# A change to a kernel

A Trainium2 kernel in raw Bass. Each change is traced through the code before it is run; then its result is given, and at the end why.

## The inputs

From the reference program:

~~~python
D_MODEL = 1024
BATCH = 1
SEQ = 2048
DEPTH = 1
CHUNK = 64
ROPE_THETA = 10000.0
EPS = 1e-6
NEG_INF = -1e30
ATT_HEAD_DIM = 64
ATT_WIDTH = D_MODEL // 2
ATT_HEADS = ATT_WIDTH // ATT_HEAD_DIM
ATT_KV_HEADS = ATT_HEADS // 4
ATT_GROUP = ATT_HEADS // ATT_KV_HEADS
KV_WIDTH = ATT_KV_HEADS * ATT_HEAD_DIM
WINDOW = 128
WINDOW_CHUNKS = WINDOW // CHUNK
WIN_KEYS = WINDOW_CHUNKS * CHUNK
HGRN_WIDTH = D_MODEL - ATT_WIDTH
HGRN_EXPAND = 128
HGRN_HEADS = HGRN_WIDTH // HGRN_EXPAND
HGRN_HEAD_K = HGRN_EXPAND
HGRN_HEAD_V = HGRN_WIDTH // HGRN_HEADS
D_MIX = ATT_WIDTH + HGRN_WIDTH
_IN_SIZES = (ATT_WIDTH, KV_WIDTH, KV_WIDTH, ATT_WIDTH,
             HGRN_WIDTH, HGRN_WIDTH, HGRN_WIDTH, HGRN_WIDTH)
P_IN = int(sum(_IN_SIZES))
SPLIT_POINTS = tuple(int(v) for v in np.cumsum(_IN_SIZES)[:-1])
kernel_name = "hybrid_swa_sink_hgrn2_block"
_drawn_inputs = setup_inputs
def setup_inputs(seed: int = 0) -> dict:
    key = jax.random.key(seed)
    ks = jax.random.split(key, 8)
    x = jax.random.normal(ks[0], (BATCH, SEQ, D_MODEL), jnp.float32)
    w_norm_pre = 1.0 + 0.01 * jax.random.normal(ks[1], (DEPTH, D_MODEL), jnp.float32)
    w_in = jax.random.normal(ks[2], (DEPTH, D_MODEL, P_IN), jnp.float32) * D_MODEL ** -0.5
    attn_sinks = 0.5 * jax.random.normal(ks[3], (DEPTH, ATT_HEADS), jnp.float32)
    hgrn_lb = 0.1 * jax.random.normal(ks[4], (DEPTH + 1, HGRN_WIDTH), jnp.float32)
    hgrn_norm = 1.0 + 0.01 * jax.random.normal(ks[5], (DEPTH, HGRN_HEAD_V), jnp.float32)
    w_out = jax.random.normal(ks[6], (DEPTH, D_MIX, D_MODEL), jnp.float32) * D_MIX ** -0.5
    w_norm_post = 1.0 + 0.01 * jax.random.normal(ks[7], (DEPTH, D_MODEL), jnp.float32)
    return {"x": x, "w_norm_pre": w_norm_pre, "w_in": w_in, "attn_sinks": attn_sinks,
            "hgrn_lb": hgrn_lb, "hgrn_norm": hgrn_norm, "w_out": w_out,
            "w_norm_post": w_norm_post}
def setup_inputs(seed=0):
    import zlib
    import numpy as np
    out = dict(_drawn_inputs(seed))
    spreads = {}
    factors = {'w_norm_pre': 3.397, 'attn_sinks': 64.0, 'hgrn_norm': 37.797, 'w_norm_post': 46.243}
    for name, (base, spread) in spreads.items():
        noise = np.random.default_rng([zlib.crc32(name.encode()), seed]).standard_normal(out[name].shape)
        drawn = base * np.exp(spread * noise) if base else spread * noise
        out[name] = __import__('jax').numpy.asarray(drawn.astype(out[name].dtype))
    for name, factor in factors.items():
        out[name] = (out[name] * factor).astype(out[name].dtype)
    return out
~~~

## The kernel

This version passes the check below. Parts that the changes do not touch are left out, as marked.

~~~python
import math
from contextlib import ExitStack
import numpy as np
import concourse.bass as bass
from concourse import mybir
FP32 = mybir.dt.float32
FP32R = mybir.dt.float32r
INT32 = mybir.dt.int32
ALU = mybir.AluOpType
ACT = mybir.ActivationFunctionType
AX = mybir.AxisListType
P = 128
SEQ, D_MODEL = 2048, 1024
N = 512
TILES = SEQ // N
KT = D_MODEL // P
CHUNK = 64
CHUNKS = N // CHUNK
PAIRS = N // P
HEADS = 4
QT = 4
EPS = 1e-6
NEG_INF = -1e30
SCALE = 0.125
ROPE_THETA = 10000.0
K_TILE, V_TILE = 0, 1
# ... lines 27 to 29 left out
WT = OUT0 + KT
ROPE_TILES = [K_TILE] + [Q0 + j for j in range(QT)]
RAW_SLOTS = 4
SPLIT_SLOT = [s for r in (4, 4, 4, 4, 4, 4, 4, 3, 3) for s in range(r)]
SPLIT_SLOT = SPLIT_SLOT * (TILES - 1) + [w % 4 for w in range(WT)]
assert len(SPLIT_SLOT) == TILES * WT and OUT0 == 26
SCORES0 = Z0 + 2
PAIR0 = H0 + 3
XSQ = [s for s in range(PAIR0 + 3, OUT0) if (s - 1 - H0) % 4 != 0][:KT]
MIXA = {SCORES0 + CHUNKS + 3: (0, 1), SCORES0 + CHUNKS + 4: (2, 3)}
H_PARTS = {OUT0 + 1: (0, 1, 2), OUT0 + 2: (3, 4, 5), OUT0 + 3: (6, 7)}
XSUM = 2
V_TURN = 4
LAST = [(b, k) for ks in (range(KT - 2), range(KT - 2, KT)) for b in (0, 1) for k in ks] + [(b, k) for b in (2, 3) for k in range(KT)]
def forget(h):
    return H0 + 4 * h
def query(h):
    return H0 + 4 * h + 1
def value(h):
    return H0 + 4 * h + 2
def gate(h):
    return H0 + 4 * h + 3
def before(i):
    return next((j for j in range(i - 1, -1, -1) if SPLIT_SLOT[j] == SPLIT_SLOT[i]), None)
def split_at(s):
    return [w for w in (s + 2, s + 3) if w - s == (2 if w % WT in (0, 1, 2, 31, 32, 33) else 3)]
def splits(t, s):
    return [t * WT + w for w in split_at(s) if 2 < t * WT + w < FRESH]
LATE = 6
FRESH = WT + LATE
DVE_LOW = range(3, FRESH)
FIRST_SPLIT = 2
ENTRY = [(w, k - lag, part) for first, last in ((0, 4), (4, 6), (6, 8)) for w in (K_TILE, V_TILE)
         for k in range(first, last + 1) for lag, part in ((0, 0), (1, 1), (1, 2)) if first <= k - lag < last]
Y_POOL = (0, 2)
class Count:
    def __init__(self, sem, per_tile):
        self.sem, self.per_tile = sem, per_tile
    def start(self, engine):
        engine.sem_inc(self.sem, self.per_tile)
    def after(self, tile, i):
        assert -self.per_tile <= i < self.per_tile
        return tile * self.per_tile + (self.per_tile + i + 1)
def hybrid_block(nc, x, x_rows, weights, cos, sin, vectors, w_post, squares, out, kept):
    ctx = ExitStack()
    with ctx:
        def sb(name, shape, dt=FP32):
            return ctx.enter_context(nc.sbuf_tensor(name, [P] + shape, dt))
        def sem(name):
            return ctx.enter_context(nc.semaphore(name))
# ... lines 80 to 93 left out
        q_mid, k_mid = sb("q_mid", [N]), sb("k_mid", [N])
        v_r, z_r, h_mix = sb("v_r", [N]), sb("z_r", [N]), sb("h_mix", [N])
# ... lines 96 to 98 left out
        kv_tok = sb("kv_tok", [2, N])
# ... lines 100 to 104 left out
        ones_r = sb("ones_r", [P], FP32R)
        ones = ones_r[:, :].bitcast(FP32)
        sq_in = sb("sq_in", [2, P])
        ident = sq_in[:, 0, :]
# ... lines 109 to 122 left out
        o_sq, o_scale = v_r, v_r
        o_sq_hi, o_sq_lo = mix_hi[:, KT - 1, :], mix_lo[:, KT - 1, :]
# ... lines 125 to 128 left out
        bank = [ctx.enter_context(nc.psum_tensor(f"bank{i}", [P, N], FP32)) for i in range(4)]
        head_b = bank[3]
        score_b, turn_b = (ctx.enter_context(nc.psum_tensor(n, [P, 2, N], FP32)) for n in ("score_b", "turn_b"))
        sum_b, att_o, value_b = turn_b[:, 0, :], turn_b[:, 0, :], turn_b[:, 1, :]
        def acc(w):
            return bank[w % 3]
# ... lines 135 to 141 left out
        stored = [sem(f"stored{i}") for i in range(2)]
        def count(name, per_tile):
            return Count(sem(name), per_tile)
        tile_done = count("tile_done", WT - 2)
        x_summed, y_done, values_turned = count("x_summed", 1), count("y_done", 8), count("values_turned", 1)
        scored, turned, weighed = (count(n, PAIRS) for n in ("scored", "turned", "weighed"))
        k_turned, v_turned, a_done, u_done = (count(n, HEADS) for n in ("k_turned", "v_turned", "a_done", "u_done"))
        o_done, o_summed = count("o_done", HEADS), count("o_summed", HEADS)
        hi_split, swapped = count("hi_split", WT), count("swapped", len(ROPE_TILES))
        gate_ln, gate_sig = (count(n, QT + HEADS) for n in ("gate_ln", "gate_sig"))
        f_ln, f_sig, f_log, f_exp = (count(n, HEADS) for n in ("f_ln", "f_sig", "f_log", "f_exp"))
        p_exp, p_turned, v_win_ready = count("p_exp", PAIRS), count("p_turned", PAIRS), count("v_win_ready", 1)
        k_ready, v_ready, o_squared, o_rstd = (count(n, HEADS) for n in ("k_ready", "v_ready", "o_squared", "o_rstd"))
        mixa_hi, mixh_hi = count("mixa_hi", QT), count("mixh_hi", HEADS)
        x_squared, h_hi_done = count("x_squared", KT), count("h_hi_done", KT)
        y_squared, x_rstd, y_rstd = count("y_squared", 8), count("x_rstd", 1), count("y_rstd", 4)
        act_step = count("act_step", 2 * (QT + HEADS) + 2 * HEADS + HEADS + 1 + 4)
        tile_read = count("tile_read", OUT0)
        roped = count("roped", len(ROPE_TILES))
        gate_arg = count("gate_arg", QT + HEADS)
        f_gate, f_scan = count("f_gate", HEADS), count("f_scan", HEADS)
        a_masked, state_done, o_gated, head_mixed = (count(n, HEADS) for n in ("a_masked", "state_done", "o_gated", "head_mixed"))
        m_sub, p_inv, gated = (count(n, PAIRS) for n in ("m_sub", "p_inv", "gated"))
# ... lines 165 to 171 left out
        lo_split = count("lo_split", WT)
# ... lines 173 to 178 left out
        def loaded(sems, uses, tile, i, n=1):
            return (sems, tile * (16 * n * uses) + 16 * n * (i + 1))
        def wait_raw(engine, i):
            engine.wait_ge(w_loaded[i % RAW_SLOTS], 16 * (i // RAW_SLOTS + 1))
        def uses(slot, start, end):
            return SPLIT_SLOT[start:end].count(slot)
        def wait_saved(engine, i):
            slot = SPLIT_SLOT[i]
            engine.wait_ge(w_saved[slot], 32 * uses(slot, LATE, min(i, FRESH)))
        def wait_slot(engine, i):
            if before(i) is None:
                return
            tile, v = divmod(before(i), WT)
            if v in (OUT0 + 3, WT - 1):
                engine.wait_ge(y_done.sem, y_done.after(tile, 3 if v == OUT0 + 3 else 7))
            else:
                engine.wait_ge(tile_done.sem, tile_done.after(tile, v - (v > OUT0 + 3)))
        def wait_split(engine, tile, w):
            slot, i = SPLIT_SLOT[tile * WT + w], tile * WT + w
            if i < FRESH:
                engine.wait_ge(lo_split.sem, lo_split.after(tile, w))
            else:
                engine.wait_ge(w_ready[slot], 32 * uses(slot, FRESH, i + 1))
        def chunk(c, n=1):
            return slice(c * CHUNK, (c + n) * CHUNK)
        def by_pair(ap):
            return ap.rearrange("p (q n) -> p q n", q=PAIRS)
        def pair(p):
            return slice(p * P, (p + 1) * P)
        block = ctx.enter_context(nc.Block())
        @block.sync
        def _(sp):
            def load_x(tile, k):
                if k == 0:
                    sp.wait_ge(h_lo_done.sem, h_lo_done.after(tile - 1, -1))
                    sp.wait_ge(x_squared.sem, x_squared.after(tile - 1, -1))
                    sp.wait_ge(finished.sem, finished.after(tile - 2, -1))
                    sp.wait_ge(finished_pool.sem, finished_pool.after(tile - 2, -1))
                sp.dma_start(x_in[:, k:k + 2, :],
                             x[bass.ts(tile, P), k * N:(k + 2) * N].rearrange("p (k n) -> p k n", n=N)).then_inc(x_quarter[k // 2], 16)
            def load_raw(i):
                if i >= RAW_SLOTS:
                    sp.wait_ge(lo_split.sem, lo_split.after(0, 0) + i - RAW_SLOTS)
                w, slot = i % WT, i % RAW_SLOTS
                sp.dma_start(w_raw[:, slot, :, :],
                             weights[w * P:(w + 1) * P, :].rearrange("p (k m) -> p k m", k=KT)).then_inc(w_loaded[slot], 16)
            def save_split(i):
                w, slot = i % WT, SPLIT_SLOT[i]
                sp.wait_ge(lo_split.sem, lo_split.after(0, 0) + i)
                for part, rows in ((w_hi, kept[0]), (w_lo, kept[1])):
                    sp.dma_start(rows[w * P:(w + 1) * P, :].rearrange("p (k m) -> p k m", k=KT),
                                 part[:, slot, :, :].bitcast(FP32)).then_inc(w_saved[slot], 16)
            def load_split(tile, w):
                slot = SPLIT_SLOT[tile * WT + w]
                wait_slot(sp, tile * WT + w)
                wait_saved(sp, tile * WT + w)
                for part, rows in ((w_hi, kept[0]), (w_lo, kept[1])):
                    sp.dma_start(part[:, slot, :, :].bitcast(FP32),
                                 rows[w * P:(w + 1) * P, :].rearrange("p (k m) -> p k m", k=KT)).then_inc(w_ready[slot], 16)
            def load_tables(t):
                sp.wait_ge(roped.sem, roped.after(t - 1, -1))
                sp.dma_start(cos_t[:, :], cos[bass.ts(t, P), :]).then_inc(tables_loaded, 16)
                sp.dma_start(sin_t[:, :], sin[bass.ts(t, P), :]).then_inc(tables_loaded, 16)
            def load_residual(t, half):
                k = half * KT // 2
                if t + 1 < TILES:
                    sp.wait_ge(h_lo_done.sem, h_lo_done.after(t + 1, k + KT // 2 - 1))
                else:
                    sp.wait_ge(h_lo_done.sem, h_lo_done.after(t, -1))
                    sp.wait_ge(x_squared.sem, x_squared.after(t, -1))
                    sp.wait_ge(finished.sem, finished.after(t - 1, -1))
                    sp.wait_ge(finished_pool.sem, finished_pool.after(t - 1, -1))
                sp.dma_start(x_in[:, k:k + KT // 2, :].rearrange("p (b h) n -> p b (h n)", h=2),
                             x_rows[bass.ds(t * N + half * 2 * P, 2 * P), :].rearrange("(b p) f -> p b f", p=P)).then_inc(res_loaded, 16)
            sp.dma_start(vec[:, :], vectors).then_inc(vec_loaded, 16)
            sp.dma_start(x_in[:, 0, :], x[0:P, 0:N]).then_inc(x_head, 16)
# ... lines 255 to 284 left out
                sp.dma_start(out[bass.ds((TILES - 1) * N + b * P, P), cols[0] * N:(cols[-1] + 1) * N].rearrange("p (h n) -> p h n", n=N),
                              q_gate[:, 2 * b + cols[0]:2 * b + cols[-1] + 1, :]).then_inc(stored[b // 2], 16)
            sp.wait_ge(stored[0], 32 * (TILES + 1))
            sp.wait_ge(stored[1], 48 * TILES + 32)
        @block.tensor
        def _(pe):
            for c in (tile_done, x_summed, y_done, values_turned, scored, turned, weighed, k_turned, v_turned, a_done, u_done, o_done, o_summed):
                c.start(pe)
            def sum_x(tile):
                pe.wait_ge(y_read.sem, y_read.after(tile, -4))
                pe.wait_ge(x_added.sem, x_added.after(tile, KT - 2))
                pe.matmul(sum_b, ones, x_acc[:, :], start=True, stop=True).then_inc(x_summed.sem, 1)
            def products(t, w, m, last):
                k, part = m // 3, m % 3
                s = SPLIT_SLOT[t * WT + w]
                stationary, moving = ((w_hi, h_hi), (w_lo, h_hi), (w_hi, h_lo))[part]
                mm = pe.matmul(acc(w)[:, :], stationary[:, s, k, :], moving[:, k, :],
                               start=(m == 0), stop=(m == 3 * KT - 1), skip_group_check=True)
                if last:
                    mm.then_inc(tile_done.sem, 1)
            def out_product(t, half, k, b, part):
                w = OUT0 + 4 * half + k // 2
                mix, weight = ((mix_hi, w_hi), (mix_lo, w_hi), (mix_hi, w_lo))[part]
                mm = pe.matmul(y_bank[half][b][:, :], mix[:, k, b * P:(b + 1) * P],
                               weight[:, SPLIT_SLOT[t * WT + w], (k % 2) * 4:(k % 2) * 4 + 4, :].rearrange("p a m -> p (a m)"),
                               start=(k == 0 and part == 0), stop=(k == KT - 1 and part == 2), skip_group_check=True)
                if k == KT - 1 and part == 2:
                    mm.then_inc(y_done.sem, 1)
                return mm
            def scores(t, q):
                if q == 0:
                    pe.wait_ge(roped.sem, roped.after(t, QT))
                    pe.wait_ge(y_read.sem, y_read.after(t, -1))
                else:
                    pe.wait_ge(m_sub.sem, m_sub.after(t, q - 1))
                for odd in range(2):
                    for hp in range(2):
                        for g in range(2):
                            half = slice(64 * g, 64 * g + 64)
                            mm = pe.matmul(score_b[:, g, pair(2 * odd + hp)],
                                           queries[half, hp, 2 * q + odd, :, :].rearrange("p j n -> p (j n)"),
                                           k_slots[half, q:q + PAIRS + odd + 1:PAIRS + odd, :], start=True, stop=True)
                mm.then_inc(scored.sem, 1)
            def turn(t, q):
                pe.wait_ge(gated.sem, gated.after(t, q - 1))
                pe.wait_ge(p_normed.sem, p_normed.after(t, q))
                for b in range(8):
                    for j in range(2):
                        half = slice(64 * j, 64 * j + 64)
                        mm = pe.transpose(turn_b[:, j, chunk(b)], probs[half, b, :], ident[half, half])
                mm.then_inc(turned.sem, 1)
            def weigh(t, q):
                pe.wait_ge(p_turned.sem, p_turned.after(t, q))
                if q == 0:
                    pe.wait_ge(v_win_ready.sem, v_win_ready.after(t, 0))
                for odd in range(2):
                    for g in range(2):
                        i = 4 * g + 2 * odd
                        mm = pe.matmul(att_o[64 * g:64 * g + 64, 2 * P * odd:2 * P * (odd + 1)], v_win[:, 2 * q + odd, 64 * g:64 * g + 64],
                                       probs_t[:, i:i + 2, :].rearrange("p h n -> p (h n)"), start=True, stop=True)
                mm.then_inc(weighed.sem, 1)
            def turn_values(t):
                pe.wait_ge(tile_read.sem, tile_read.after(t, V_TILE))
                pe.wait_ge(y_read.sem, y_read.after(t, -2))
                for p in range(PAIRS):
                    mm = pe.transpose(value_b[:, pair(p)], v_t[:, pair(p)], ident)
                mm.then_inc(values_turned.sem, 1)
            def turn_keys(t, h):
                pe.wait_ge(k_mid_done.sem, k_mid_done.after(t, h))
                pe.wait_ge(o_rstd.sem, o_rstd.after(t, h - 1))
                for p in range(PAIRS):
                    mm = pe.transpose(head_b[:, pair(p)], k_mid[:, pair(p)], ident)
                mm.then_inc(k_turned.sem, 1)
            def turn_inputs(t, h):
                pe.wait_ge(k_ready.sem, k_ready.after(t, h))
                pe.wait_ge(tile_read.sem, tile_read.after(t, value(h)))
                for p in range(PAIRS):
                    mm = pe.transpose(head_b[:, pair(p)], v_r[:, pair(p)], ident)
                mm.then_inc(v_turned.sem, 1)
            def head_scores(t, h):
                pe.wait_ge(v_ready.sem, v_ready.after(t, h))
                for p in range(PAIRS):
                    mm = pe.matmul(head_b[:, pair(p)], k_mid[:, pair(p)], q_mid[:, pair(p)], start=True, stop=True)
                mm.then_inc(a_done.sem, 1)
            def head_states(t, h):
                pe.wait_ge(a_masked.sem, a_masked.after(t, h))
                for p in range(PAIRS):
                    mm = pe.matmul(head_b[:, pair(p)], kv_tok[:, 0, pair(p)], kv_tok[:, 1, pair(p)], start=True, stop=True)
                mm.then_inc(u_done.sem, 1)
            def head_out(t, h):
                pe.wait_ge(state_done.sem, state_done.after(t, h))
                for p in range(PAIRS):
                    pe.matmul(head_b[:, pair(p)], kv_tok[:, 1, pair(p)], a_t[:, pair(p)],
                              start=True, stop=False, skip_group_check=True)
                    mm = pe.matmul(head_b[:, pair(p)], read_state[:, p, :], q_mid[:, pair(p)],
                                   start=False, stop=True, skip_group_check=True)
                mm.then_inc(o_done.sem, 1)
            def head_sum(t, h):
                pe.wait_ge(o_low.sem, o_low.after(t, h))
                pe.wait_ge(o_gated.sem, o_gated.after(t, h))
                pe.matmul(head_b[:, :], ones_r[:, :], o_sq_hi, start=True, stop=False, skip_group_check=True)
                pe.matmul(head_b[:, :], ones_r[:, :], o_sq_lo, start=False, stop=True,
                          skip_group_check=True).then_inc(o_summed.sem, 1)
            def between(t, w, m):
                q, odd = divmod(w - SCORES0, 2)
                if w == XSUM and m == (0 if t else 8):
                    pe.wait_ge(stored[1], 32)
                    sum_x(t)
                if w == V_TURN and m == 12:
                    turn_values(t)
                if m == 4 and not odd:
                    if 0 <= q < PAIRS:
                        scores(t, q)
                    if 1 <= q <= PAIRS:
                        turn(t, q - 1)
                for h in range(HEADS):
                    if w == gate(h) and m == 4:
                        turn_keys(t, h)
                    if w == gate(h) and m == 10:
                        turn_inputs(t, h)
                    if w == gate(h) and m == 17:
                        head_scores(t, h)
                    if w == gate(h) + 1 and m == 8:
                        head_states(t, h)
                    if w == gate(h) + 2 and m == 12:
                        head_out(t, h)
                    if w == gate(h) + 3 and m == 20:
                        head_sum(t, h)
                if m == 17 and not odd and 1 <= q <= PAIRS:
                    weigh(t, q - 1)
            pe.wait_ge(dve_setup, 1)
            for i in range(8):
                pe.matmul(head_b[:, 0:P], ones, ones, start=True, stop=True)
            for t in range(TILES):
                if t == 0:
                    for w, k, part in ENTRY:
                        if k == 0 and part == 0:
                            pe.wait_ge(y_read.sem, y_read.after(0, (2, 3)[w] - 8))
                            pe.wait_ge(hi_split.sem, hi_split.after(0, w))
                        if k == 0 and part == 1:
                            wait_split(pe, 0, w)
# ... lines 426 to 430 left out
                for w in range(0 if t else V_TILE + 1, OUT0):
# ... lines 432 to 434 left out
                    else:
                        pe.wait_ge(tile_read.sem, tile_read.after(t, w - 3))
                    for m in range(3 * KT):
                        if w == 0 and m % 3 == 0:
                            pe.wait_ge(h_lo_done.sem, h_lo_done.after(t, m // 3))
                        between(t, w, m)
                        products(t, w, m, m == 3 * KT - 1)
                pe.wait_ge(mixa_lo.sem, mixa_lo.after(t, QT - 1))
                order = [(2 * w + i, b) for w in range(3) for b in range(4) for i in range(2)] + [(KT - 2, b) for b in range(4)]
                step = 3 * (KT - 1)
                for i, (k, b) in enumerate(order):
                    for part in range(3):
                        between(t, OUT0 + (3 * i + part) // step, (3 * i + part) % step)
                        if part == 0 and i % 8 == 0:
                            wait_split(pe, t, OUT0 + i // 8)
                        if part == 0 and k == 0 and b:
                            pe.wait_ge(tile_read.sem, tile_read.after(t, OUT0 - 4 + b))
                        if part == 0 and i % 8 == 0 and k == KT - 2:
                            pe.wait_ge(mixh_lo.sem, mixh_lo.after(t, HEADS - 2))
                        mm = out_product(t, 0, k, b, part)
                    if i % 8 == 7:
                        mm.then_inc(tile_done.sem, 1)
                pe.wait_ge(mixh_lo.sem, mixh_lo.after(t, HEADS - 1))
                for b in range(4):
                    for part in range(3):
                        mm = out_product(t, 0, KT - 1, b, part)
                if t + 1 < TILES:
                    for w in range(4):
# ... lines 463 to 467 left out
                        if w < 3:
                            mm.then_inc(tile_done.sem, 1)
                else:
                    for b, k in LAST:
                        if b == 0 and k % 2 == 0:
                            wait_split(pe, t, OUT0 + 4 + k // 2)
                        for part in range(3):
                            out_product(t, 1, k, b, part)
        @block.scalar
        def _(act):
            for c in (hi_split, swapped, gate_ln, gate_sig, f_ln, f_sig, f_log, f_exp, p_exp, p_turned, v_win_ready, k_ready, v_ready,
                      o_squared, o_rstd, mixa_hi, mixh_hi, x_squared, h_hi_done, y_squared, x_rstd, y_rstd, act_step):
                c.start(act)
            act.preload_act_table_set("natural_log_exp_and_others")
            for i in range(2):
                act.dma_start(sq_in[:, i, :], squares[:, i * P:(i + 1) * P]).then_inc(stored[1], 16)
            links = [0]
            def then(tile, instruction):
                instruction.then_inc(act_step.sem, 1)
                act.wait_ge(act_step.sem, act_step.after(tile, links[0]))
                links[0] += 1
            def split_hi(i):
                wait_slot(act, i)
                wait_saved(act, i)
                wait_raw(act, i)
                act.activation(w_hi[:, SPLIT_SLOT[i], :, :], w_raw[:, i % RAW_SLOTS, :, :], ACT.Copy).then_inc(hi_split.sem, 1)
            def log1p_exp(tile, src, dst):
                then(tile, act.activation(dst, src, ACT.Abs))
                then(tile, act.activation(dst, dst, ACT.Exp, scale=-1.0))
                return act.activation(dst, dst, ACT.Ln, bias=1.0)
            def gate_first(t, i):
                act.wait_ge(tile_read.sem, tile_read.after(t, Z0 + i if i < QT else gate(i - QT)))
                act.wait_ge(gate_done.sem, gate_done.after(t, i - 1))
                log1p_exp(t, g_b[:, :], g_a[:, :]).then_inc(gate_ln.sem, 1)
            def gate_second(t, i):
                act.wait_ge(gate_arg.sem, gate_arg.after(t, i))
                act.activation(g_a[:, :], g_a[:, :], ACT.Exp).then_inc(gate_sig.sem, 1)
            def exp_scores(t, q):
                act.wait_ge(m_sub.sem, m_sub.after(t, q))
                act.activation(sink_d[:, :], sink_d[:, :], ACT.Exp, scale=SCALE)
                act.activation(probs[:, :, :], probs[:, :, :], ACT.Exp, scale=SCALE).then_inc(p_exp.sem, 1)
            def rstd(tile, src, dst, width, bias=eps[:, :]):
                then(tile, act.activation(dst, src, ACT.Ln, scale=1.0 / width, bias=bias))
                return act.activation(dst, dst, ACT.Exp, scale=-0.5)
            def square_x(tile, k):
                act.wait_ge(x_quarter[k // 2], 16 * (tile + 1))
                if k:
                    act.wait_ge(x_added.sem, x_added.after(tile, k - 2))
                dst = x_acc if k == 0 else x_sq
                act.activation(dst[:, :], x_in[:, k, :], ACT.Square).then_inc(x_squared.sem, 1)
            def round_h(tile, k):
                act.activation(h_hi[:, k, :], x_in[:, k, :], ACT.Copy, scale=w_pre[:, k:k + 1]).then_inc(h_hi_done.sem, 1)
            def square_y(t, half, b):
                i = 4 * half + b
                act.wait_ge(y_done.sem, y_done.after(t, i))
                act.wait_ge(y_squared.sem, y_squared.after(t, i - 1))
                act.activation(f_c[:, :], y_bank[half][b][:, :], ACT.Square, accum_out=y_sq[:, i:i + 1]).then_inc(y_squared.sem, 1)
# ... lines 525 to 540 left out
            for t in range(TILES):
                links[0] = 0
                for s in range(WT):
# ... lines 544 to 546 left out
                    if s == XSUM:
                        act.wait_ge(x_summed.sem, x_summed.after(t, 0))
                        rstd(t, sum_b, x_scale[:, :], D_MODEL).then_inc(x_rstd.sem, 1)
                    for k in H_PARTS.get(s, ()) if t + 1 < TILES else ():
                        round_h(t + 1, k)
# ... lines 552 to 554 left out
                    if s - 1 in ROPE_TILES:
                        r = ROPE_TILES.index(s - 1)
                        dst = (f_b, f_d)[r % 2]
                        act.wait_ge(tile_done.sem, tile_done.after(t, s - 1))
                        act.wait_ge(roped.sem, roped.after(t, r - 2))
                        act.wait_ge(k_mid_done.sem, k_mid_done.after(t, -1))
                        for b in range(4):
                            copy = act.activation(dst[32 * b:32 * b + 32, :], acc(s - 1)[32 * (b ^ 1):32 * (b ^ 1) + 32, :], ACT.Copy)
                        copy.then_inc(swapped.sem, 1)
                    if z is not None:
                        gate_first(t, z)
                    if kind == 0:
                        act.wait_ge(tile_read.sem, tile_read.after(t, forget(h)))
                        log1p_exp(t, f_b[:, :], f_a[:, :]).then_inc(f_ln.sem, 1)
                    if kind == 1:
                        act.wait_ge(f_scan.sem, f_scan.after(t, h))
                        act.activation(f_b[:, :], f_c[:, :], ACT.Exp, scale=-1.0)
                        act.activation(to_mid[:, h % 2, :], g_mid[:, :], ACT.Exp)
                        act.activation(to_end[:, h % 2, :], by_pair(f_c[:, :])[:, :, P - 1], ACT.Exp)
                        act.activation(f_d[:, :], f_c[:, :], ACT.Exp).then_inc(f_exp.sem, 1)
                    if kind == 3:
                        gate_first(t, QT + h)
                    for head in range(HEADS):
                        if s == gate(head):
                            act.wait_ge(k_turned.sem, k_turned.after(t, head))
                            act.activation(kv_tok[:, 0, :], head_b[:, :], ACT.Copy).then_inc(k_ready.sem, 1)
                    if not odd and 1 <= q <= PAIRS:
                        act.wait_ge(turned.sem, turned.after(t, q - 1))
                        act.activation(probs_t[:, :, :].rearrange("p b (j n) -> p j b n", j=2),
                                       turn_b[:, :, :].rearrange("p j (b n) -> p j b n", b=8), ACT.Copy).then_inc(p_turned.sem, 1)
                    for head in range(HEADS):
                        if s == gate(head):
                            act.wait_ge(v_turned.sem, v_turned.after(t, head))
                            act.activation(kv_tok[:, 1, :], head_b[:, :], ACT.Copy).then_inc(v_ready.sem, 1)
                    if z is not None:
                        gate_second(t, z)
                    if kind == 0:
                        act.wait_ge(f_arg.sem, f_arg.after(t, h))
                        act.activation(f_a[:, :], f_a[:, :], ACT.Exp).then_inc(f_sig.sem, 1)
                    if kind == 3:
                        gate_second(t, QT + h)
                    for head in range(HEADS):
                        if s == gate(head) + 4:
                            act.wait_ge(head_mixed.sem, head_mixed.after(t, head))
                            act.activation(mix_hi[:, QT + head, :], h_mix[:, :], ACT.Copy).then_inc(mixh_hi.sem, 1)
                    for i in splits(t, s) if s != K_TILE + 1 else ():
                        split_hi(i)
                    if not odd and 0 <= q < PAIRS:
                        exp_scores(t, q)
                    if kind == 0:
                        act.wait_ge(f_gate.sem, f_gate.after(t, h))
                        act.activation(f_b[:, :], f_b[:, :], ACT.Ln).then_inc(f_log.sem, 1)
                    for head in range(HEADS):
                        if s == gate(head) + 2:
                            act.wait_ge(o_done.sem, o_done.after(t, head))
                            act.activation(o_sq_hi, head_b[:, :], ACT.Square)
                            act.activation(o_sq[:, :], head_b[:, :], ACT.Square).then_inc(o_squared.sem, 1)
                        if s == gate(head) + 3:
                            act.wait_ge(o_summed.sem, o_summed.after(t, head))
                            rstd(t, head_b[:, :], o_scale[:, :], P).then_inc(o_rstd.sem, 1)
                    if s == V_TURN + 1:
                        turned_v = by_pair(value_b)
                        act.wait_ge(values_turned.sem, values_turned.after(t, 0))
                        act.activation(v_win[0:64, 0::2, :], turned_v[0:64, :, :], ACT.Copy)
                        act.activation(v_win[64:128, 2::2, :], turned_v[64:128, 0:PAIRS - 1, :], ACT.Copy)
                        act.activation(v_win[:, 1::2, :], turned_v, ACT.Copy).then_inc(v_win_ready.sem, 1)
                    for j in MIXA.get(s, ()):
                        act.wait_ge(gated.sem, gated.after(t, PAIRS - 1))
                        act.activation(mix_hi[:, j, :], q_gate[:, QT + j, :], ACT.Copy).then_inc(mixa_hi.sem, 1)
                    if s in XSQ and t + 1 < TILES:
                        square_x(t + 1, XSQ.index(s))
# ... lines 626 to 628 left out
                for b in range(4):
# ... lines 630 to 632 left out
                    act.wait_ge(y_squared.sem, y_squared.after(t, 4 + b))
                    rstd(t, y_sq[:, 4 + b:5 + b], y_scale[:, b:b + 1], D_MODEL, y_bias[:, b:b + 1]).then_inc(y_rstd.sem, 1)
                if t + 1 < TILES:
                    for b, cols in ((0, (0, 1)), (1, (0, 1)), (2, (0, 1)), (3, (0,)), (3, (1,))):
# ... lines 637 to 649 left out
            def then(tile, instruction):
                instruction.then_inc(dve_step.sem, 1)
                dve.wait_ge(dve_step.sem, dve_step.after(tile, links[0]))
                links[0] += 1
            def low_h(tile, k):
                dve.wait_ge(h_hi_done.sem, h_hi_done.after(tile, k))
                dve.scalar_tensor_tensor(h_lo[:, k, :], x_in[:, k, :], w_pre[:, k:k + 1], h_hi[:, k, :],
                                         ALU.mult, ALU.subtract).then_inc(h_lo_done.sem, 1)
            def split_lo(i):
                dve.wait_ge(hi_split.sem, hi_split.after(0, 0) + i)
                if i in (DVE_LOW.start, DVE_LOW.stop):
                    dve.wait_ge(lo_split.sem, lo_split.after(0, 0) + i - 1)
                s = SPLIT_SLOT[i]
                dve.tensor_tensor(w_lo[:, s, :, :], w_raw[:, i % RAW_SLOTS, :, :], w_hi[:, s, :, :], ALU.subtract).then_inc(lo_split.sem, 1)
# ... lines 664 to 695 left out
            def per_chunk(ap):
                return ap.rearrange("p (c n) -> p c n", n=CHUNK)
# ... lines 698 to 716 left out
            def gate_scale(t, w, i):
                dve.wait_ge(tile_done.sem, tile_done.after(t, w))
                dve.wait_ge(gate_done.sem, gate_done.after(t, i - 1))
                dve.tensor_tensor(g_b[:, :], acc(w)[:, :], x_scale[:, :], ALU.mult).then_inc(tile_read.sem, 1)
            def gate_first(t, i):
                dve.wait_ge(gate_ln.sem, gate_ln.after(t, i))
                dve.scalar_tensor_tensor(g_a[:, :], g_b[:, :], 0.0, g_a[:, :], ALU.min, ALU.subtract).then_inc(gate_arg.sem, 1)
            def gate_second(t, i, dst):
                dve.wait_ge(gate_sig.sem, gate_sig.after(t, i))
                if i < QT:
                    dve.tensor_tensor(dst, g_b[:, :], g_a[:, :], ALU.mult).then_inc(gate_done.sem, 1)
                else:
                    dve.scalar_tensor_tensor(dst, g_b[:, :], w_head, g_a[:, :], ALU.mult, ALU.mult).then_inc(gate_done.sem, 1)
            def mask_head(t, h):
                dve.wait_ge(a_done.sem, a_done.after(t, h))
                dve.tensor_scalar(read_state[:, 0, :], carry[:, h, :], to_mid[:, h % 2, 0:1], None, ALU.mult)
                dve.copy_predicated(by_pair(a_t[:, :]), causal.unsqueeze(1).broadcast_to([P, PAIRS, P]),
                                    by_pair(head_b[:, :])).then_inc(a_masked.sem, 1)
# ... lines 735 to 748 left out
            def gate_head(t, h):
                dve.wait_ge(gate_done.sem, gate_done.after(t, QT + h))
                dve.wait_ge(o_squared.sem, o_squared.after(t, h))
                dve.tensor_tensor(h_mix[:, :], head_b[:, :], z_r[:, :], ALU.mult).then_inc(o_gated.sem, 1)
            def mix_head(t, h):
                dve.wait_ge(o_rstd.sem, o_rstd.after(t, h))
                dve.wait_ge(o_gated.sem, o_gated.after(t, h))
                dve.tensor_tensor(h_mix[:, :], h_mix[:, :], o_scale[:, :], ALU.mult).then_inc(head_mixed.sem, 1)
# ... lines 757 to 778 left out
            def softmax_sums(t, q):
                dve.wait_ge(p_exp.sem, p_exp.after(t, q))
                dve.wait_ge(p_normed.sem, p_normed.after(t, q - 1))
                then(t, dve.reduce_sum(s_sum[:, :], probs[:, :, :], axis=AX.X))
                then(t, dve.tensor_tensor(s_sum[:, :], s_sum[:, :], sink_d[:, :], ALU.add))
                dve.reciprocal(s_inv[:, :], s_sum[:, :]).then_inc(p_inv.sem, 1)
            def copy_y(t, half, b):
                dve.wait_ge(y_squared.sem, y_squared.after(t, 4 * half + b))
                dve.tensor_tensor(q_gate[:, 2 * b + half, :], y_bank[half][b][:, :], w_post_t[:, half, :], ALU.mult).then_inc(y_read.sem, 1)
# ... lines 788 to 886 left out
        def _(pool):
            for c in (lo_split, k_mid_done, o_low, p_normed, mixa_lo, mixh_lo, x_added,
                      y_scaled, finished_pool):
                c.start(pool)
            def split_lo(i):
                pool.wait_ge(hi_split.sem, hi_split.after(0, 0) + i)
                if i in (DVE_LOW.start, DVE_LOW.stop):
                    pool.wait_ge(lo_split.sem, lo_split.after(0, 0) + i - 1)
                s = SPLIT_SLOT[i]
                pool.tensor_tensor(w_lo[:, s, :, :], w_raw[:, i % RAW_SLOTS, :, :], w_hi[:, s, :, :], ALU.subtract).then_inc(lo_split.sem, 1)
            def norm_probs(t, q):
                pool.wait_ge(p_inv.sem, p_inv.after(t, q))
                pool.tensor_tensor(probs[:, :, :], probs[:, :, :], s_inv[:, :].unsqueeze(2).broadcast_to([P, 8, P]),
                                   ALU.mult).then_inc(p_normed.sem, 1)
            def add_x(tile, k):
                pool.wait_ge(x_squared.sem, x_squared.after(tile, k))
                pool.wait_ge(x_added.sem, x_added.after(tile, k - 2))
                pool.tensor_tensor(x_acc[:, :], x_acc[:, :], x_sq[:, :], ALU.add).then_inc(x_added.sem, 1)
            pool.memset(carry[:, :, :], 0.0)
            pool.memset(k_t[:, 0, PAIRS, :], 0.0)
            pool.memset(v_win[:, 0, :], 0.0)
            pool.memset(a_t[:, :], 0.0)
            pool.memset(probs[:, :, :].rearrange("p (g c h) m -> p g c h m", g=2, c=2)[:, :, 0, :, CHUNK:], NEG_INF).then_inc(pool_setup, 1)
            pool.wait_ge(lo_split.sem, lo_split.after(0, 2))
            for t in range(TILES):
                for s in range(WT):
                    q, odd = divmod(s - SCORES0, 2)
                    h_of, kind = divmod(s - 1 - H0, 4) if H0 < s <= OUT0 else (0, None)
                    if s - 1 in XSQ[1:] and t + 1 < TILES:
                        add_x(t + 1, XSQ.index(s - 1))
                    for j in MIXA.get(s - 1, ()):
                        pool.wait_ge(mixa_hi.sem, mixa_hi.after(t, j))
                        pool.tensor_tensor(mix_lo[:, j, :], q_gate[:, QT + j, :], mix_hi[:, j, :], ALU.subtract).then_inc(mixa_lo.sem, 1)
                    for h in range(HEADS):
                        if s == gate(h) + 3:
                            pool.wait_ge(o_squared.sem, o_squared.after(t, h))
                            pool.tensor_tensor(o_sq_lo, o_sq[:, :], o_sq_hi, ALU.subtract).then_inc(o_low.sem, 1)
                        if s == gate(h) + 5 and h < HEADS - 1:
                            pool.wait_ge(mixh_hi.sem, mixh_hi.after(t, h))
                            pool.tensor_tensor(mix_lo[:, QT + h, :], h_mix[:, :], mix_hi[:, QT + h, :],
                                               ALU.subtract).then_inc(mixh_lo.sem, 1)
                    if odd and 0 <= q < PAIRS:
                        norm_probs(t, q)
                    for i in splits(t, s):
                        if i not in DVE_LOW:
                            split_lo(i)
                    if kind == 1:
                        pool.wait_ge(f_exp.sem, f_exp.after(t, h_of))
                        pool.wait_ge(a_done.sem, a_done.after(t, h_of - 1))
                        pool.tensor_tensor(k_mid[:, :], f_a[:, :], f_b[:, :], ALU.mult).then_inc(k_mid_done.sem, 1)
                pool.wait_ge(y_read.sem, y_read.after(t, 3))
                pool.wait_ge(res_loaded, t * 32 + 32)
                for b in Y_POOL:
                    y = q_gate[:, 2 * b, :]
                    pool.wait_ge(y_rstd.sem, y_rstd.after(t, b))
                    pool.tensor_tensor(y, y, y_scale[:, b:b + 1].broadcast_to([P, N]), ALU.mult).then_inc(y_scaled.sem, 1)
                    pool.wait_ge(y_scaled.sem, y_scaled.after(t, b // 2))
                    pool.tensor_tensor(y, y, x_in[:, 2 * b, :], ALU.add).then_inc(finished_pool.sem, 1)
def weight_tiles(w_in, w_out):
    head = lambda start, j: slice(start + 64 * j, start + 64 * j + 64)
# ... lines 947 to 957 left out
def rope_tables():
    half = 32
    inv = np.float32(ROPE_THETA) ** (-np.arange(half, dtype=np.float32) / np.float32(half))
    angle = inv[:, None] * np.arange(SEQ, dtype=np.float32)[None, :]
    cos, sin = np.cos(angle), np.sin(angle)
    cos, sin = np.concatenate([cos] * 4, axis=0), np.concatenate([-sin, sin, -sin, sin], axis=0)
    tiled = lambda a: np.ascontiguousarray(a.reshape(P, TILES, N).transpose(1, 0, 2).reshape(TILES * P, N), dtype=np.float32)
    return tiled(cos), tiled(sin)
def kernel(x, w_norm_pre, w_in, attn_sinks, hgrn_lb, hgrn_norm, w_out, w_norm_post):
# ... lines 967 to 985 left out
    aps = [nc.dram_tensor(name, a.shape, FP32, kind="ExternalInput").ap() for name, a in arrays.items()]
    out = nc.dram_tensor("out", (SEQ, D_MODEL), FP32, kind="ExternalOutput").ap()
    kept = [nc.dram_tensor(f"kept_{part}", (WT * P, KT * P), FP32, kind="Internal").ap() for part in ("hi", "lo")]
# ... lines 989 to 992 left out
~~~

## The check

Each version is built for the chip and then run in the instruction-level simulator with its race detector on. The run must end, and the outputs must be finite and agree with the reference within bounds. A version can fail by a data race, a semaphore race, a deadlock, NaN or inf, wrong values, a read of memory that it has not written, or a refusal by the build. The simulator fills memory that was never written with NaN and refuses most reads of bytes that still belong to an earlier tile.

## Change 1, to the kernel above

~~~diff
--- before.py
+++ after.py
@@ -36,7 +36,7 @@
 SCORES0 = Z0 + 2
 PAIR0 = H0 + 3
 XSQ = [s for s in range(PAIR0 + 3, OUT0) if (s - 1 - H0) % 4 != 0][:KT]
-MIXA = {SCORES0 + CHUNKS + 3: (0, 1), SCORES0 + CHUNKS + 4: (2, 3)}
+MIXA = {SCORES0 + CHUNKS + 4: (0, 1), SCORES0 + CHUNKS + 5: (2, 3)}
 H_PARTS = {OUT0 + 1: (0, 1, 2), OUT0 + 2: (3, 4, 5), OUT0 + 3: (6, 7)}
 XSUM = 2
 V_TURN = 4
@@ -145,13 +145,13 @@
         tile_done = count("tile_done", WT - 2)
         x_summed, y_done, values_turned = count("x_summed", 1), count("y_done", 8), count("values_turned", 1)
         scored, turned, weighed = (count(n, PAIRS) for n in ("scored", "turned", "weighed"))
-        k_turned, v_turned, a_done, u_done = (count(n, HEADS) for n in ("k_turned", "v_turned", "a_done", "u_done"))
+        kv_turned, a_done, u_done = (count(n, HEADS) for n in ("kv_turned", "a_done", "u_done"))
         o_done, o_summed = count("o_done", HEADS), count("o_summed", HEADS)
         hi_split, swapped = count("hi_split", WT), count("swapped", len(ROPE_TILES))
         gate_ln, gate_sig = (count(n, QT + HEADS) for n in ("gate_ln", "gate_sig"))
         f_ln, f_sig, f_log, f_exp = (count(n, HEADS) for n in ("f_ln", "f_sig", "f_log", "f_exp"))
         p_exp, p_turned, v_win_ready = count("p_exp", PAIRS), count("p_turned", PAIRS), count("v_win_ready", 1)
-        k_ready, v_ready, o_squared, o_rstd = (count(n, HEADS) for n in ("k_ready", "v_ready", "o_squared", "o_rstd"))
+        kv_ready, o_squared, o_rstd = (count(n, HEADS) for n in ("kv_ready", "o_squared", "o_rstd"))
         mixa_hi, mixh_hi = count("mixa_hi", QT), count("mixh_hi", HEADS)
         x_squared, h_hi_done = count("x_squared", KT), count("h_hi_done", KT)
         y_squared, x_rstd, y_rstd = count("y_squared", 8), count("x_rstd", 1), count("y_rstd", 4)
@@ -288,7 +288,7 @@
             sp.wait_ge(stored[1], 48 * TILES + 32)
         @block.tensor
         def _(pe):
-            for c in (tile_done, x_summed, y_done, values_turned, scored, turned, weighed, k_turned, v_turned, a_done, u_done, o_done, o_summed):
+            for c in (tile_done, x_summed, y_done, values_turned, scored, turned, weighed, kv_turned, a_done, u_done, o_done, o_summed):
                 c.start(pe)
             def sum_x(tile):
                 pe.wait_ge(y_read.sem, y_read.after(tile, -4))
@@ -317,6 +317,9 @@
                     pe.wait_ge(y_read.sem, y_read.after(t, -1))
                 else:
                     pe.wait_ge(m_sub.sem, m_sub.after(t, q - 1))
+                for h in range(HEADS):
+                    if gate(h) + 1 == SCORES0 + 2 * q:
+                        pe.wait_ge(kv_ready.sem, kv_ready.after(t, h))
                 for odd in range(2):
                     for hp in range(2):
                         for g in range(2):
@@ -349,24 +352,23 @@
                 for p in range(PAIRS):
                     mm = pe.transpose(value_b[:, pair(p)], v_t[:, pair(p)], ident)
                 mm.then_inc(values_turned.sem, 1)
-            def turn_keys(t, h):
+            def head_scores(t, h):
                 pe.wait_ge(k_mid_done.sem, k_mid_done.after(t, h))
+                pe.wait_ge(tile_read.sem, tile_read.after(t, value(h)))
+                pe.wait_ge(m_sub.sem, m_sub.after(t, PAIRS - 1 if gate(h) >= SCORES0 + CHUNKS else (gate(h) - SCORES0) // 2))
                 pe.wait_ge(o_rstd.sem, o_rstd.after(t, h - 1))
-                for p in range(PAIRS):
-                    mm = pe.transpose(head_b[:, pair(p)], k_mid[:, pair(p)], ident)
-                mm.then_inc(k_turned.sem, 1)
-            def turn_inputs(t, h):
-                pe.wait_ge(k_ready.sem, k_ready.after(t, h))
-                pe.wait_ge(tile_read.sem, tile_read.after(t, value(h)))
-                for p in range(PAIRS):
-                    mm = pe.transpose(head_b[:, pair(p)], v_r[:, pair(p)], ident)
-                mm.then_inc(v_turned.sem, 1)
-            def head_scores(t, h):
-                pe.wait_ge(v_ready.sem, v_ready.after(t, h))
+                for a, src in enumerate((k_mid, v_r)):
+                    for p in range(PAIRS):
+                        for j in range(2):
+                            half = slice(64 * j, 64 * j + 64)
+                            mm = pe.transpose(score_b[:, j, chunk(PAIRS * a + p)], src[half, pair(p)], ident[half, half])
+                mm.then_inc(kv_turned.sem, 1)
+                pe.wait_ge(o_gated.sem, o_gated.after(t, h - 1))
                 for p in range(PAIRS):
                     mm = pe.matmul(head_b[:, pair(p)], k_mid[:, pair(p)], q_mid[:, pair(p)], start=True, stop=True)
                 mm.then_inc(a_done.sem, 1)
             def head_states(t, h):
+                pe.wait_ge(kv_ready.sem, kv_ready.after(t, h))
                 pe.wait_ge(a_masked.sem, a_masked.after(t, h))
                 for p in range(PAIRS):
                     mm = pe.matmul(head_b[:, pair(p)], kv_tok[:, 0, pair(p)], kv_tok[:, 1, pair(p)], start=True, stop=True)
@@ -381,9 +383,8 @@
                 mm.then_inc(o_done.sem, 1)
             def head_sum(t, h):
                 pe.wait_ge(o_low.sem, o_low.after(t, h))
-                pe.wait_ge(o_gated.sem, o_gated.after(t, h))
-                pe.matmul(head_b[:, :], ones_r[:, :], o_sq_hi, start=True, stop=False, skip_group_check=True)
-                pe.matmul(head_b[:, :], ones_r[:, :], o_sq_lo, start=False, stop=True,
+                pe.matmul(score_b[:, 1, :], ones_r[:, :], o_sq_hi, start=True, stop=False, skip_group_check=True)
+                pe.matmul(score_b[:, 1, :], ones_r[:, :], o_sq_lo, start=False, stop=True,
                           skip_group_check=True).then_inc(o_summed.sem, 1)
             def between(t, w, m):
                 q, odd = divmod(w - SCORES0, 2)
@@ -398,19 +399,15 @@
                     if 1 <= q <= PAIRS:
                         turn(t, q - 1)
                 for h in range(HEADS):
-                    if w == gate(h) and m == 4:
-                        turn_keys(t, h)
-                    if w == gate(h) and m == 10:
-                        turn_inputs(t, h)
-                    if w == gate(h) and m == 17:
+                    if w == gate(h) and m == 8:
                         head_scores(t, h)
                     if w == gate(h) + 1 and m == 8:
                         head_states(t, h)
-                    if w == gate(h) + 2 and m == 12:
+                    if w == gate(h) + 2 and m == 8:
                         head_out(t, h)
-                    if w == gate(h) + 3 and m == 20:
+                    if w == gate(h) + 3 and m == 18:
                         head_sum(t, h)
-                if m == 17 and not odd and 1 <= q <= PAIRS:
+                if m == 20 and not odd and 1 <= q <= PAIRS:
                     weigh(t, q - 1)
             pe.wait_ge(dve_setup, 1)
             for i in range(8):
@@ -475,7 +472,7 @@
                             out_product(t, 1, k, b, part)
         @block.scalar
         def _(act):
-            for c in (hi_split, swapped, gate_ln, gate_sig, f_ln, f_sig, f_log, f_exp, p_exp, p_turned, v_win_ready, k_ready, v_ready,
+            for c in (hi_split, swapped, gate_ln, gate_sig, f_ln, f_sig, f_log, f_exp, p_exp, p_turned, v_win_ready, kv_ready,
                       o_squared, o_rstd, mixa_hi, mixh_hi, x_squared, h_hi_done, y_squared, x_rstd, y_rstd, act_step):
                 c.start(act)
             act.preload_act_table_set("natural_log_exp_and_others")
@@ -574,18 +571,15 @@
                         act.activation(f_d[:, :], f_c[:, :], ACT.Exp).then_inc(f_exp.sem, 1)
                     if kind == 3:
                         gate_first(t, QT + h)
-                    for head in range(HEADS):
-                        if s == gate(head):
-                            act.wait_ge(k_turned.sem, k_turned.after(t, head))
-                            act.activation(kv_tok[:, 0, :], head_b[:, :], ACT.Copy).then_inc(k_ready.sem, 1)
                     if not odd and 1 <= q <= PAIRS:
                         act.wait_ge(turned.sem, turned.after(t, q - 1))
                         act.activation(probs_t[:, :, :].rearrange("p b (j n) -> p j b n", j=2),
                                        turn_b[:, :, :].rearrange("p j (b n) -> p j b n", b=8), ACT.Copy).then_inc(p_turned.sem, 1)
                     for head in range(HEADS):
                         if s == gate(head):
-                            act.wait_ge(v_turned.sem, v_turned.after(t, head))
-                            act.activation(kv_tok[:, 1, :], head_b[:, :], ACT.Copy).then_inc(v_ready.sem, 1)
+                            act.wait_ge(kv_turned.sem, kv_turned.after(t, head))
+                            act.activation(kv_tok[:, :, :].rearrange("p a (b j n) -> p j (a b) n", j=2, n=CHUNK),
+                                           score_b[:, :, :].rearrange("p j (b n) -> p j b n", n=CHUNK), ACT.Copy).then_inc(kv_ready.sem, 1)
                     if z is not None:
                         gate_second(t, z)
                     if kind == 0:
@@ -611,7 +605,7 @@
                             act.activation(o_sq[:, :], head_b[:, :], ACT.Square).then_inc(o_squared.sem, 1)
                         if s == gate(head) + 3:
                             act.wait_ge(o_summed.sem, o_summed.after(t, head))
-                            rstd(t, head_b[:, :], o_scale[:, :], P).then_inc(o_rstd.sem, 1)
+                            rstd(t, score_b[:, 1, :], o_scale[:, :], P).then_inc(o_rstd.sem, 1)
                     if s == V_TURN + 1:
                         turned_v = by_pair(value_b)
                         act.wait_ge(values_turned.sem, values_turned.after(t, 0))
~~~

### Trace

1. Hunks in order.
- `MIXA` moves from steps 19, 20 to 20, 21 (mix_hi and mix_lo slots 0..3).
- `kv_turned` replaces `k_turned` and `v_turned`; `kv_ready` replaces `k_ready` and `v_ready`. The start lists follow.
- `scores` gains a `kv_ready` wait when `gate(h) + 1 == SCORES0 + 2 * q`.
- `turn_keys` and `turn_inputs` go. `head_scores` transposes k_mid and v_r into both banks of `score_b`, then writes `head_b`.
- `head_states` gains a `kv_ready` wait.
- `head_sum` writes `score_b[:, 1, :]` and loses its `o_gated` wait.
- In `between`, head_scores moves to m=8, head_out to 8, head_sum to 18 and weigh to 20.
- ACT makes one copy from score_b to kv_tok, and its rstd reads `score_b[:, 1, :]`.

2. Constants. OUT0 = 26 with two K/V tiles, four Q, four Z and sixteen H gives Z0=6, H0=10, SCORES0=8, WT=34. Gates are 13, 17, 21, 25. Scores run at w=8, 10, 12, 14; turns and weighs at 10, 12, 14, 16. head_states runs at 14, 18, 22, 26, head_out at 15, 19, 23, 27, head_sum at 16, 20, 24, 28.

3. MIXA. ACT copies at s=20, 21 after `gated.after(t, PAIRS - 1)`, and Pool subtracts at s=21, 22. PE waits for `mixa_lo.after(t, QT - 1)` before the out products at w=26. Reader and writer stay ordered.

4. Layout of the new transposes. `src[half, pair(p)]` is [64,128], so each output is [128,64] at `score_b[:, j, chunk(4a+p)]`: a=0 fills chunks 0..3, a=1 chunks 4..7. The copy puts chunk (a,b) of bank j at kv_tok[a, 128b+64j+n], which is the old content. `(a b)` merges because 4*128 = 512 equals the a stride. ACT has three free dims, fp32 out to SBUF: legal. Row tile j always writes bank j, so two row tiles never meet in one bank, which the Trainium skill's PSUM page would forbid.

5. Does the h=0 transpose at w=13 m=8 overwrite scores still being read? `(13 - 8) // 2` = 2, so PE waits for m_sub(t,2), covering scores written at w=12. softmax_first is left out, but `scores` itself treats m_sub(q-1) as the release. scores(3) at w=14 m=4 waits for `kv_ready.after(t, h)` with h=0, since 14 = 8+6, so the ACT copy is finished there.

6. Could the m_sub(2) wait at w=13 deadlock? In the old order ACT passed `exp_scores(t, 2)` at s=12, which waits for m_sub(2), before giving k_ready at s=13, and PE needed k_ready within w=13. The dependency already existed; no new cycle.

7. Heads 1..3. At w=17, 21, 25 the index is PAIRS-1, so m_sub(3) is waited for. `o_rstd.after(t, h - 1)` closes the Ln read of score_b[:,1] from head h-1. The head_b matmul waits for `o_gated.after(t, h - 1)`, and gate_head waits for o_squared, so both readers of head_b are covered.

8. Removed waits. v_r is next overwritten by ACT's o_sq after o_done(h), later on PE than the transposes. k_mid(h+1) on Pool waits for a_done(h), incremented after them. kv_tok is rewritten only after kv_turned(h), which follows head_out(h-1) on PE. head_states waits for kv_ready before reading kv_tok. These are covered.

9. head_sum(0) at w=16 m=18: turn(t,3) at m=4 already waited for p_normed(3), which follows m_sub(3), so bank 1 is free. ACT at s=16 serves turned(3), then o_summed(0); PE issues m=4, 18, 20 in that order, and weigh(3) needs only p_turned(3). No cycle.

10. Who else uses score_b around w=25..34? All eight banks are named: bank0..2, head_b, score_b x2, turn_b x2. The `y_bank` definition is left out; its waits constrain it. ENTRY waits for y_read indices 2 and 3 before acc(0)=bank0 and acc(1)=bank1. The out products wait for tile_read 23, 24, 25 for b=1, 2, 3, i.e. banks 2, 0, 1. So y_bank[0] is [X, bank2, bank0, bank1].

11. Which bank is X? sum_x into turn_b[:,0] waits for `y_read.after(tile, -4)`, index 4, in half 1. turn_values into turn_b[:,1] waits for -2, index 6, also a half-1 position; neither wait would be needed at that depth if the bank were index 0. head_b cannot be X: head_states(3) and head_out(3) write it at w=26 and 27 while y_bank[0] accumulates. That leaves a score_b bank, and moving head_sum to bank 1 points to X = `score_b[:, 0, :]`.

12. Then the last head. At w=25 m=8, head_scores(t,3) transposes into both score_b banks and increments kv_turned. ACT at s=25 runs `act.activation(kv_tok..., score_b[:, :, :]..., ACT.Copy)`, incrementing kv_ready(3). PE goes on to w=26: `mixa_lo.after(t, QT - 1)` (Pool s=22), `between(t, 26, 0)`, which does nothing, `wait_split(pe, t, OUT0)`, and then `out_product(t, 0, 0, 0, 0)` with start=True into X. The tile_read wait has `and b`, so b=0 skips it.

13. Is kv_ready(3) waited for by anything before that? In `scores` only gate(0)+1 = 14 matches a score step; 26 does not. `head_states(t, 3)` waits at w=26 m=8, after eight products, of which the first six, (0,b=0) and (1,b=0), write X. For t=0 wait_split follows ACT's split_hi(26) at s=23, before s=25; for later tiles w_ready follows loads not tied to ACT s=25. The a_done chain does not pass through kv_ready. Nothing orders ACT's read of score_b[:,0] before PE's write.

14. Did the old code have this? Before, score_b's last reader was covered by m_sub(3), and the kv copies read head_b. The hazard is new. If X were bank 1 instead, the same gap would exist, and head_sum(3) at w=28 would also overwrite the accumulating y.

15. Cross-tile: half 1 starts after `mixh_lo.after(t, HEADS - 1)`, behind o_rstd(3), and scores(t+1,0) waits for y_read -1. Both close.

16. Weighing. Most of the rewrite is ordered. The exposed place is head 3's kv copy against the first out product, already in tile 0. It rests on the deduced bank map, whose definition is unprinted; given that map, a read and a write of one PSUM bank on two engines have no ordering wait, and the race detector would be expected to report it before values are compared. If X were a turn_b bank the version would pass.

Verdict before the run: it fails with a data race (chance of passing: 27 in 100).

### Result

The version failed with a data race.

~~~text
PsumBankConflict: PSUM bank conflict (core 0): PE WRITE(score_b) and the earlier Activation READ(score_b) both use PSUM bank 4, partitions 0-31, and nothing orders them: the earlier instruction is Activation instruction #179 and engine PE is only synchronized with Activation instructions through #177.
Prior Instruction I-5963 : ACT Activation wait:S[kv_turned]>=8 out=[dt.float32@kv_tok_set:[[1024, 128], [64, 2], [128, 8], [1, 64]]] in=[dt.float32@score_b_set:[[1024, 128], [1, 1024]], 0, 1, 0] func=ActivationFunctionType.Copy  update:S[kv_ready]++1
Current Instruction I-1722 :  PE Matmult wait:S[lo_split]>=61 out=[dt.float32@score_b_set:[[1024, 128], [1, 512]]] in=[dt.float32r@w_hi_set+2048:[[4096, 128], [1, 512]], dt.float32r@mix_hi_set:[[4096, 128], [1, 128]]] start_tensor_calc=True stop_tensor_calc=False tile_size=(128, 128) tile_position=(0, 0) 
~~~

## Trying a fix

Steps 12 and 13 found this fault. `S[kv_turned]>=8` marks head 3's copy in tile 0; `S[lo_split]>=61` marks the first out product. Bank 4 is `score_b[:, 0, :]`, step 11's X. PE knows Activation through #177, not #179, so it needs `kv_ready` for head 3 first.

~~~diff
--- before.py
+++ after.py
@@ -438,4 +438,5 @@
                         products(t, w, m, m == 3 * KT - 1)
                 pe.wait_ge(mixa_lo.sem, mixa_lo.after(t, QT - 1))
+                pe.wait_ge(kv_ready.sem, kv_ready.after(t, HEADS - 1))
                 order = [(2 * w + i, b) for w in range(3) for b in range(4) for i in range(2)] + [(KT - 2, b) for b in range(4)]
                 step = 3 * (KT - 1)
~~~

The new wait orders the copy's read of both `score_b` banks before the out products in every tile. ACT makes that copy at s=25 from transposes issued at w=25, so it should need nothing from w=26, and `head_states` already waits for the same count. No increment changes. What remains is a hidden fault in the half-1 banks or the next tile, where `mixh_lo` and `y_read` appear to cover the moved `head_sum`. Chance of passing: 85 in 100.

The patched version passed the check.

The run confirms that the added wait removes the conflict and that no further fault shows in the simulator; the patched version was not run on a chip. The patch cures the fault. X is the target of the first product after the wait, so no unneeded order is added there, and the change is kept whole. For head 3, the `kv_ready` wait in `head_states` is now redundant.

## Why change 1 failed

The rule is in the message and agrees with the Trainium skill's PSUM page: a TensorE write and a ScalarE read may not share a bank and quadrant at once. Before the change the kv copies read `head_b`, and the last readers of `score_b` were released through the `m_sub` and `p_normed` waits. On a chip an overlap raises `PSUM_COLLISION` and corrupts the read. How often they overlap was not run.

The trace in hindsight. The trace's verdict was right. Steps 12 and 13 decided it and hold: 3i + part = 8 leaves products 0 to 7 before the wait in `head_states`, six of them into X.

Steps 10 and 11 deduced the unprinted `y_bank` from the waits. The message settles X as the first bank of `score_b`, so the alternatives in steps 14 and 16 fall away. Step 13's remark that later tiles' loads are "not tied to ACT s=25" rests partly on left-out sync-engine lines and stays open. The patched version makes the wait in every tile, so its pass does not depend on that remark.

To carry over. When a change moves scratch data into a PSUM bank that another phase also writes, check for the last use of the scratch that the other phase's first write to that bank is ordered after its reader, and not merely that a later instruction on the same engine is.
